# A change to a kernel

A Trainium2 kernel in raw Bass. Each change is traced through the code before it is run; then its result is given, and at the end why.

## The inputs

From the reference program:

~~~python
D_MODEL = 1024
BATCH = 1
SEQ = 256
DEPTH = 1
HEAD_DIM = 64
NSA_HEADS = 8
NSA_GROUPS = 2
NSA_HPG = NSA_HEADS // NSA_GROUPS
CMP_LEN = 32
CMP_STRIDE = 16
CMP_HIDDEN = 256
SEL_BLOCK = 64
SEL_TOPN = 16
WINDOW = 512
SB_HEADS = 8
Q_BLOCK = 128
ROPE_THETA = 10000.0
PEER_HEADS = 8
PEER_NKEYS = 128
PEER_N_EXPERTS = PEER_NKEYS * PEER_NKEYS
PEER_QDIM = 256
PEER_TOPK = 16
PEER_CHUNK = 128
EPS = 1e-6
NEG = -1e30
NSA_W = NSA_HEADS * HEAD_DIM
KV_W = NSA_GROUPS * HEAD_DIM
SB_W = SB_HEADS * HEAD_DIM
IN_WIDTH = NSA_W + 6 * KV_W + 3 * NSA_HEADS + 3 * SB_W + 2 * D_MODEL
kernel_name = "hybrid_nsa_stickbreaking_peer_block"
_drawn_inputs = setup_inputs
def setup_inputs(seed: int = 0) -> dict:
    key = jax.random.key(seed)
    ks = jax.random.split(key, 20)
    f = jnp.float32
    nrm = lambda k, shape, sc: jax.random.normal(k, shape, f) * sc
    L = DEPTH
    return {
        "x": nrm(ks[0], (BATCH, SEQ, D_MODEL), 1.0),
        "norm1_g": 1.0 + nrm(ks[1], (L, D_MODEL), 0.02),
        "w_in": nrm(ks[2], (L, D_MODEL, IN_WIDTH), D_MODEL ** -0.5),
        "q_norm_g": 1.0 + nrm(ks[3], (L, HEAD_DIM), 0.02),
        "k_norm_g": 1.0 + nrm(ks[4], (L, 3, HEAD_DIM), 0.02),
        "cmp_pos_k": nrm(ks[5], (L, CMP_LEN, HEAD_DIM), 0.1),
        "cmp_pos_v": nrm(ks[6], (L, CMP_LEN, HEAD_DIM), 0.1),
        "cmp_k_w1": nrm(ks[7], (L, CMP_LEN * HEAD_DIM, CMP_HIDDEN), (CMP_LEN * HEAD_DIM) ** -0.5),
        "cmp_k_w2": nrm(ks[8], (L, CMP_HIDDEN, HEAD_DIM), CMP_HIDDEN ** -0.5),
        "cmp_v_w1": nrm(ks[9], (L, CMP_LEN * HEAD_DIM, CMP_HIDDEN), (CMP_LEN * HEAD_DIM) ** -0.5),
        "cmp_v_w2": nrm(ks[10], (L, CMP_HIDDEN, HEAD_DIM), CMP_HIDDEN ** -0.5),
        "w_branch_nsa": nrm(ks[11], (L, NSA_W, D_MODEL), NSA_W ** -0.5),
        "w_branch_sb": nrm(ks[12], (L, SB_W, D_MODEL), SB_W ** -0.5),
        "w_out": nrm(ks[13], (L, D_MODEL, D_MODEL), D_MODEL ** -0.5),
        "norm2_g": 1.0 + nrm(ks[14], (L, D_MODEL), 0.02),
        "peer_w_query": nrm(ks[15], (L, D_MODEL, PEER_HEADS * PEER_QDIM), D_MODEL ** -0.5),
        "peer_subkeys": nrm(ks[16], (L, 2, PEER_NKEYS, PEER_QDIM // 2), (PEER_QDIM // 2) ** -0.5),
        "peer_u": nrm(ks[17], (L, PEER_N_EXPERTS, D_MODEL), D_MODEL ** -0.5),
        "peer_v": nrm(ks[18], (L, PEER_N_EXPERTS, D_MODEL), 0.5),
    }
def setup_inputs(seed=0):
    import zlib
    import numpy as np
    out = dict(_drawn_inputs(seed))
    spreads = {}
    factors = {'q_norm_g': 4.612, 'k_norm_g': 5.526, 'cmp_pos_k': 2.995}
    for name, (base, spread) in spreads.items():
        noise = np.random.default_rng([zlib.crc32(name.encode()), seed]).standard_normal(out[name].shape)
        drawn = base * np.exp(spread * noise) if base else spread * noise
        out[name] = __import__('jax').numpy.asarray(drawn.astype(out[name].dtype))
    for name, factor in factors.items():
        out[name] = (out[name] * factor).astype(out[name].dtype)
    return out
~~~

## The kernel

This version passes the check below. Parts that the changes do not touch are left out, as marked.

~~~python
from contextlib import ExitStack
import numpy as np
import concourse.bass as bass
from concourse import mybir
F32 = mybir.dt.float32
F32R = mybir.dt.float32r
U32 = mybir.dt.uint32
ALU = mybir.AluOpType
ACT = mybir.ActivationFunctionType
AXX = mybir.AxisListType.X
P = 128
D = 1024
T = 256
TB = T // P
KT = D // P
HD = 64
NH = 8
NG = 2
NC_ = (T - 32) // 16 + 1
CL = 32
CH = 256
TOPK = 16
NK = 128
NBLK = 128
EPS = 1e-6
NEG = -1e30
SCALE = 0.125
T_KC, T_VC = 0, 1
T_KV, T_Q = (2, 3, 4, 5), (10, 11, 12, 13)
T_W1 = (6, 7, 8, 9, 14, 15, 16, 17)
T_QSB, T_KSB = 18, 22
T_VSB = 26
T_GATE = 30
T_BR = 46
T_WQ = 62
N_PRE = 78
N_ALL = N_PRE + 2 * NBLK
RING = 4
SPLIT = 3
UNROLL = 12
WARM = 3
ROUTER = 62
NGRP = T // 4
HALF = NBLK // 2
EARLY = 7
TILES_KEYS, TILES_PAIRS = 14, 25
TILES_NUMBERS = ROUTER - 2 - TILES_KEYS - TILES_PAIRS
PARAMS = dict(g2=8, qg=64, kgc=64, kgs=128, posk=16, posv=16, w2k=128, w2v=128, subk=256, gw=192)
CONSTS = dict(cos=128, sin=128, cosc=64, sinc=64, tri=128, ones=128, mask=384 + 2 * NC_, msb=384, hasc=1, fold=32)
KEPT = dict(ident=128, iota=128, iota16=16, g1=8)
def offsets(table):
    out, at = {}, 0
    for k, n in table.items():
        out[k] = (at, n)
        at += n
    return out, at
PAR, NPAR = offsets(PARAMS)
CST, NCST = offsets(CONSTS)
KEP, NKEP = offsets(KEPT)
def build(nc, x_d, wpre_d, u_d, v_d, par_d, cst_d, kep_d, out_d):
    with ExitStack() as ctx:
        def sb(name, shape, dt=F32):
            return ctx.enter_context(nc.sbuf_tensor(name, shape, dt))
        def sem(name):
            return ctx.enter_context(nc.semaphore(name))
        bank = [ctx.enter_context(nc.psum_tensor(f"bank{i}", [P, 512], F32)) for i in range(8)]
        u_bank = (bank[5], bank[3], bank[4])
        q_bank = [(bank[a], bank[b]) for a, b in ((1, 2), (4, 5), (1, 2), (4, 5), (1, 2), (0, 3), (4, 5), (1, 2))]
        big = sb("big", [P, NBLK * T])
        raw = sb("raw", [P, RING, 1024])
        hi = sb("hi", [P, SPLIT, 1024], F32R)
        lo = sb("lo", [P, SPLIT, 1024], F32R)
        xhi = sb("xhi", [P, 8, T], F32R)
        xlo = sb("xlo", [P, 8, T], F32R)
        auxh = sb("auxh", [P, SPLIT * T], F32R)
        auxl = sb("auxl", [P, SPLIT * T], F32R)
        kep = sb("kep", [P, NKEP])
        eT = sb("eT", [P, 3, T])
        gw2 = sb("gw2", [P, T, 2], F32R)
        same = sb("same", [P, 2, 4, HALF])
        oneA = sb("oneA", [P, 2, 4, 2, HALF], F32R)
        gsum = sb("gsum", [P, HALF, 4])
        oneB = sb("oneB", [P, 2, 4, P], F32R)
        flatA, flatB = (oneA[:, :, :, :, :].rearrange("p q t r k -> p (q t r k)"),
                        oneB[:, :, :, :].rearrange("p q t k -> p (q t k)"))
        flatG = gw2[:, :, :].rearrange("p t r -> p (t r)")
        ohi = [flat[:, z * T:(z + 1) * T] for flat, n in ((flatB, 4), (auxh, 3), (flatG, 1)) for z in range(n)]
        olo = [flat[:, z * T:(z + 1) * T] for flat, n in ((flatA, 4), (auxl, 3)) for z in range(n)] + [flatG[:, T:2 * T]]
        out_parts = ((0, 4, flatB, flatA), (4, 3, auxh[:, :], auxl[:, :]), (7, 1, flatG[:, 0:T], flatG[:, T:2 * T]))
        mixh, mixl = xhi[:, 0:2, :], xlo[:, 0:2, :]
        xq = [flat[:, 2 * z * T:2 * (z + 1) * T] for flat, n in ((flatB, 2), (flatA, 2), (auxh, 1), (auxl, 1), (flatG, 1))
              for z in range(n)]
        xqh = [two[:, 0:T] for two in xq] + [auxh[:, 2 * T:3 * T]]
        xql = [two[:, T:2 * T] for two in xq] + [auxl[:, 2 * T:3 * T]]
        gwh, gwl = (gw2[:, :, :].rearrange("p t r -> p (t r)")[:, z * 192:(z + 1) * 192] for z in range(2))
        out_parts_v = ((0, 0, 512), (0, 512, 512), (1, 0, 512), (1, 512, 512))
        at = [0]
        def carve(n, start=None):
            if start is not None:
                at[0] = start
            a = at[0]
            at[0] += n
            assert at[0] <= NBLK * T
            return big[:, a:a + n]
        h = carve(TB * D).rearrange("p (b d) -> p b d", b=TB)
        par = carve(NPAR)
        cst = carve(NCST)
        def pv(k):
            a, n = PAR[k]
            return par[:, a:a + n]
        def cv_(k):
            a, n = CST[k]
            return cst[:, a:a + n]
        ident = kep[:, KEP["ident"][0]:KEP["ident"][0] + P]
        iota = kep[:, KEP["iota"][0]:KEP["iota"][0] + P]
        iota16 = kep[:, KEP["iota16"][0]:KEP["iota16"][0] + 16]
        g1 = kep[:, KEP["g1"][0]:KEP["g1"][0] + 8]
        xs = carve(TB * D).rearrange("p (b d) -> p b d", b=TB)
        st = carve(64)
        eps = carve(1)
        gcq, gsq = (carve(128).rearrange("p (b d) -> p b d", b=2) for _ in range(2))
        gck, gsk = (carve(256).rearrange("p (b s d) -> p b s d", b=2, s=2) for _ in range(2))
        gcc, gsc = carve(64), carve(64)
        nrm_at = at[0]
        nrm_n, nrm_a, nrm_b, nrm_q, nrm_c = carve(512), carve(512), carve(512), carve(512), carve(128)
        qrot = carve(1024).rearrange("p (b c) -> p b c", b=2)
        krdup = carve(1024).rearrange("p (b s c) -> p b s c", b=2, s=4)
        kcd = carve(256)
        vsw = carve(512).rearrange("p (b c) -> p b c", b=2)
        vcs = carve(128)
        qT = carve(1024).rearrange("p (a t) -> p a t", a=4)
        kT = carve(1024).rearrange("p (a t) -> p a t", a=4)
        kcT = carve(32).rearrange("p (g c) -> p g c", g=2)
        qsbT = carve(1024).rearrange("p (a t) -> p a t", a=4)
        ksbT = carve(1024).rearrange("p (a t) -> p a t", a=4)
        vsb = carve(1024).rearrange("p (b c) -> p b c", b=2)
        ghid = carve(120)
        zeros = carve(2 * CH)
        hidn = zeros[0:30, :]
        gsig = carve(48)
        gexpT = carve(T)[0:24, :]
        ggate = carve(48).rearrange("p (h c) -> p h c", c=6)
        sm = [z.rearrange("p (i c) -> p i c", i=2)
              for z in (carve(2 * 828), xs.rearrange("p b d -> p (b d)")[:, 0:2 * 828])]
        att = carve(4 * 32).rearrange("p (q i c) -> p q i c", q=2, i=2)
        pT = (carve(1024), qrot.rearrange("p b c -> p (b c)"))
        stick_x, stick_l = (carve(768).rearrange("p (i c) -> p i c", i=2) for _ in range(2))
        stick_p, stick_m = (big[:, nrm_at + 768 * z:nrm_at + 768 * (z + 1)].rearrange("p (i c) -> p i c", i=2)
                            for z in range(2))
        stick_a = krdup.rearrange("p b s c -> p (b s c)")[:, 0:768].rearrange("p (i c) -> p i c", i=2)
        z_bank = (bank[2], bank[1])
        gates_at = at[0]
        gates = carve(4096).rearrange("p (a t) -> p a t", a=16)
        stok = big[:, gates_at:gates_at + 962]
        hparts = gates[:, 4:6, :]
        oT = carve(2048).rearrange("p (a t) -> p a t", a=8)
        mrg = carve(2 * 768).rearrange("p (q c) -> p q c", q=2)
        rB = qrot[:, 0, 0:T]
        xn = krdup.rearrange("p b s c -> p (b s c)")[:, 0:2 * T].rearrange("p (q t) -> p q t", q=2)
        qst = cst[:, 0:1024].rearrange("p (q c) -> p q c", q=2)
        w1 = carve(8 * 1024, start=24576).rearrange("p (n c) -> p n c", n=8)
        sc = carve(4096, start=23040)
        tkv, tki = carve(512), carve(512)
        cval = carve(256)
        caf, cbf = carve(256), carve(256)
        i1f, i2f = carve(256), carve(256)
        gwt = carve(256)
        stg2 = [carve(256) for _ in range(2)]
        stg = [carve(256) for _ in range(4)]
        eqt = [[carve(256) for _ in range(2)] for _ in range(2)]
        key_at = tki.bitcast(U32)
        pair_row, pair_col = caf.bitcast(U32), cbf.bitcast(U32)
        smx = carve(32)
        rs2 = carve(2)
        assert at[0] <= NBLK * T
        loaded = [sem(f"tile_loaded{i}") for i in range(RING)]
        par_in = sem("par_in")
        cst_in = sem("cst_in")
# ... lines 179 to 182 left out
        hi_done = sem("hi_done")
        lo_done = sem("lo_done")
        tile_used = sem("tile_used")
        dve_step = sem("dve_step")
        act_step = sem("act_step")
        N = {}
        def S(name):
            if name not in N:
                N[name] = sem(name)
            return N[name]
        def is_split(n):
            return n not in T_W1
        def splits(n):
            return n - sum(w < n for w in T_W1)
        def slot(n):
            return splits(n) % SPLIT
        def slot_user(n):
            m = n - 1
            while not is_split(m) or splits(m) > splits(n) - SPLIT:
                m -= 1
            return m
        def branch_tile(i):
            return T_BR + max(2 * i - 1, 0)
        def out_tile(i):
            return T_BR + min(2 * i + 2, 15)
        def mix_splits(i):
            first = branch_tile(i) + SPLIT
            return range(first, first + (1 if i == 0 else 3 if i == 7 else 2))
        def each_tile(eng, count, body):
            steps = count // UNROLL
            if steps > 1:
                with eng.Fori(0, steps) as i:
                    for j in range(UNROLL):
                        body(i, j)
                for j in range(count - steps * UNROLL):
                    body(steps, j)
            else:
                for j in range(count):
                    body(0, j)
        block = ctx.enter_context(nc.Block())
        @block.sync
        def _(sp):
            for f in range(2):
                c = slice(f * 512, (f + 1) * 512)
                sp.dma_start(h[:, 0, c], x_d[0:P, c]).then_inc(x0_in[f], 16)
            for f in range(2):
                c = slice(f * 512, (f + 1) * 512)
                sp.dma_start(h[:, 1, c], x_d[P:2 * P, c]).then_inc(x1_in[f], 16)
            def load(slot, src):
                sp.dma_start(raw[:, slot, :], src).then_inc(loaded[slot], 16)
            load(0, wpre_d[0])
            load(1, wpre_d[1])
            sp.dma_start(par, par_d).then_inc(par_in, 16)
            load(2, wpre_d[2])
            sp.dma_start(cst, cst_d).then_inc(cst_in, 16)
            load(3, wpre_d[3])
            w1_between = {5: (0, 1), 10: (2,), 11: (3,), 12: (4, 5), 13: (6, 7)}
            for n in range(RING, T_QSB + RING):
                if is_split(n):
                    sp.wait_ge(lo_done, splits(n) - RING + 1)
                    load(splits(n) % RING, wpre_d[n])
                for z in w1_between.get(n, ()):
                    sp.dma_start(w1[:, z, :], wpre_d[T_W1[z]]).then_inc(w1_in[z], 16)
            def stream(src, first, at_, count):
                def one(i, j):
                    sp.wait_ge(lo_done, i * UNROLL + splits(first + at_ + j - RING + 1))
                    load(splits(first + at_ + j) % RING,
                         src[bass.ds(i * UNROLL + (at_ + j), 1)].rearrange("a p c -> (a p) c"))
                each_tile(sp, count, one)
            begin = T_QSB + RING
            stream(wpre_d, 0, begin, T_WQ + 8 - begin)
            sp.wait_ge(S("h_sum"), 2 * TB)
            for b in range(TB):
                sp.dma_start(out_d[b * P:(b + 1) * P, :], h[:, b, :]).then_inc(S("h_saved"), 16)
            stream(wpre_d, 0, T_WQ + 8, N_PRE - T_WQ - 8)
            stream(u_d, N_PRE, 0, NBLK)
            stream(v_d, N_PRE + NBLK, 0, HALF)
            sp.wait_ge(S("h_saved"), 16 * TB)
            sp.wait_ge(tile_used, N_PRE + NBLK + T // 32)
            for b in range(TB):
                sp.dma_start(h[:, b, :], out_d[b * P:(b + 1) * P, :]).then_inc(S("h_back"), 16)
            stream(v_d, N_PRE + NBLK, HALF, HALF)
            for z, (b, c, w) in enumerate(out_parts_v):
                sp.wait_ge(S("out_ready"), z + 1)
                sp.dma_start(out_d[b * P:(b + 1) * P, c:c + w], h[:, b, c:c + w]).then_inc(S("stored"), 16)
            sp.wait_ge(S("stored"), 16 * len(out_parts_v))
        @block.tensor
        def _(pe):
            def need(n):
                pe.wait_ge(hi_done, splits(n + 1))
                pe.wait_ge(lo_done, splits(n + 1))
            def tposed(n, out):
                need(n)
                s = slot(n)
                for k in range(KT):
                    xh, xl = (xhi[:, k, :], xlo[:, k, :]) if n < T_WQ else (xqh[k], xql[k])
                    wh, wl = hi[:, s, k * P:(k + 1) * P], lo[:, s, k * P:(k + 1) * P]
                    pe.matmul(out, wh, xh, start=(k == 0), stop=False)
                    pe.matmul(out, wh, xl, start=False, stop=False)
                    m = pe.matmul(out, wl, xh, start=False, stop=(k == KT - 1))
                m.then_inc(tile_used, 1)
            def two_tiles_x_high_first(n, out, low_out, m, out_m, low_out_m, x_ready, both_m=None):
                need(n)
                xx = [(xhi[:, k, :], xlo[:, k, :]) if n < T_WQ else (xqh[k], xql[k]) for k in range(KT)]
                s, sm = slot(n), slot(m)
                own_low = low_out is not out
                def x_low(k):
                    pe.wait_ge(S("xlo_ready"), x_ready + k + 1)
                    return pe.matmul(low_out, hi[:, s, k * P:(k + 1) * P], xx[k][1], start=own_low and k == 0,
                                     stop=(k == KT - 1), skip_group_check=True)
                for k, (xh, _) in enumerate(xx):
                    pe.wait_ge(S("xhi_ready"), x_ready + k + 1)
                    pe.matmul(out, hi[:, s, k * P:(k + 1) * P], xh, start=(k == 0), stop=False, skip_group_check=True)
                    pe.matmul(out, lo[:, s, k * P:(k + 1) * P], xh, start=False, stop=own_low and k == KT - 1,
                              skip_group_check=True)
                for k in range(4):
                    x_low(k)
                pe.wait_ge(hi_done, splits(m + 1))
                if own_low:
                    pe.matmul(both_m, hi[:, sm, 0:P], xq[0], start=True, stop=False, skip_group_check=True)
                for k, (xh, _) in enumerate(xx):
                    if k or not own_low:
                        pe.matmul(out_m, hi[:, sm, k * P:(k + 1) * P], xh, start=(k == 0), stop=False,
                                  skip_group_check=True)
                for k in range(4, KT):
                    done = x_low(k)
                done.then_inc(tile_used, 1)
                for k, (_, xl) in enumerate(xx):
                    if k or not own_low:
                        pe.matmul(low_out_m, hi[:, sm, k * P:(k + 1) * P], xl, start=False,
                                  stop=own_low and k == KT - 1, skip_group_check=True)
                pe.wait_ge(lo_done, splits(m + 1))
                for k, (xh, _) in enumerate(xx):
                    done = pe.matmul(out_m, lo[:, sm, k * P:(k + 1) * P], xh, start=False, stop=(k == KT - 1),
                                     skip_group_check=True)
                done.then_inc(tile_used, 1)
            def tposed_low_last(n, out):
                s = slot(n)
                pe.wait_ge(hi_done, splits(n + 1))
                xx = [(xhi[:, k, :], xlo[:, k, :]) if n < T_WQ else (xqh[k], xql[k]) for k in range(KT)]
                for k, (xh, xl) in enumerate(xx):
                    wh = hi[:, s, k * P:(k + 1) * P]
                    pe.matmul(out, wh, xh, start=(k == 0), stop=False)
                    pe.matmul(out, wh, xl, start=False, stop=False)
                pe.wait_ge(lo_done, splits(n + 1))
                for k, (xh, _) in enumerate(xx):
                    m = pe.matmul(out, lo[:, s, k * P:(k + 1) * P], xh, start=False, stop=(k == KT - 1))
                m.then_inc(tile_used, 1)
            def query_tile(n, out):
                need(n)
                s = slot(n)
                for k in range(KT):
                    wh, wl = hi[:, s, k * P:(k + 1) * P], lo[:, s, k * P:(k + 1) * P]
                    if k < len(xq):
                        pe.matmul(out, wh, xq[k], start=(k == 0), stop=False, skip_group_check=True)
                    else:
                        pe.matmul(out[:, 0:T], wh, xqh[k], start=False, stop=False, skip_group_check=True)
                        pe.matmul(out[:, T:2 * T], wh, xql[k], start=False, stop=True, skip_group_check=True)
                    m = pe.matmul(out[:, 0:T], wl, xqh[k], start=False, stop=(k == KT - 1), skip_group_check=True)
                m.then_inc(tile_used, 1)
            def normal(n, i, outs):
                need(n)
                s = slot(n)
                for b in range(TB):
                    for kk in range(2):
                        k = 2 * i + kk
                        wh, wl = hi[:, s, kk * 512:kk * 512 + 512], lo[:, s, kk * 512:kk * 512 + 512]
                        xh, xl = xhi[:, k, b * P:(b + 1) * P], xlo[:, k, b * P:(b + 1) * P]
# ... lines 351 to 354 left out
            def transpose_x():
                for b, ks in ((0, range(7)), (1, range(2)), (0, range(7, KT)), (1, range(2, KT))):
                    pe.wait_ge(S("xs_ready"), b + 1)
                    for k in ks:
                        m = pe.matmul(bank[4 + k // 2][:, (k % 2) * T + b * P:(k % 2) * T + (b + 1) * P],
                                      h[:, b, k * P:(k + 1) * P], xs[:, b, 0:P], start=True, stop=True)
                        if b and k % 2:
                            m.then_inc(S("xT_ready"), 1)
            def transpose_h():
                for k in range(KT):
                    if k % 4 == 0:
                        pe.wait_ge(S("h_sum"), TB * (k // 4 + 1))
                    for b in range(TB):
                        m = pe.transpose(bank[4 + k // 2][:, (k % 2) * T + b * P:(k % 2) * T + (b + 1) * P],
                                         h[:, b, k * P:(k + 1) * P], ident)
                    if k % 2:
                        m.then_inc(S("xT_ready"), 1)
            def rstd_rows():
                pe.wait_ge(S("xs_ready"), 3)
                for b in range(TB):
                    m = pe.matmul(bank[0][:, b * P:(b + 1) * P], cv_("ones"), xs[:, b, 0:P], start=True, stop=True)
                m.then_inc(S("rB_ready"), 1)
# ... lines 377 to 404 left out
            def gate_logits_T():
                pe.wait_ge(S("gn_exp"), 1)
                pe.wait_ge(S("tok"), 2)
                for b in range(TB):
                    m = pe.transpose(bank[3][:, 32 * b:32 * b + 24], gexpT[:, b * P:(b + 1) * P], ident[0:24, 0:24])
                m.then_inc(S("gnT_ready"), 1)
# ... lines 411 to 420 left out
            def qksb_tile(j):
                tposed(T_QSB + j, bank[(0, 3)[j // 2 % 2]][:, j % 2 * T:(j % 2 + 1) * T])
# ... lines 423 to 502 left out
            def gate_tile(g):
                if g:
                    pe.wait_ge(S("gate_exp"), g)
                else:
                    pe.wait_ge(S("kcT_out"), 1)
                tposed(T_GATE + g, bank[0][:, 0:T])
# ... lines 509 to 526 left out
            def log_sums(p):
                pe.wait_ge(S("l_masked"), p + 1)
                for i in range(2):
                    L = stick_l[:, i, :]
                    pe.matmul(z_bank[i][:, 0:T], cv_("tri"), L[:, 0:T], start=True, stop=False)
                    pe.matmul(z_bank[i][:, P:T], cv_("ones"), L[:, T:384], start=False, stop=True)
                    m = pe.matmul(z_bank[i][:, T:384], cv_("tri"), L[:, T:384], start=True, stop=True)
                m.then_inc(S("after"), 1)
# ... lines 535 to 656 left out
            def loop_need(i, n):
                pe.wait_ge(hi_done, i * UNROLL + splits(n + 1))
                pe.wait_ge(lo_done, i * UNROLL + splits(n + 1))
# ... lines 660 to 697 left out
            def g_and_u(i, j):
                g_group(i, j, 0)
                u_tile(i, j, HALF)
# ... lines 701 to 719 left out
            def last_two():
                for b, c, w in out_parts_v:
                    for j in (NBLK - 2, NBLK - 1):
                        n = V0 + j
# ... lines 724 to 729 left out
                        for st_, (a_, w_) in enumerate(((wh, hi), (wh, lo), (wl, hi))):
                            m = pe.matmul(bank[2 * b + c // 512][:, c % 512:c % 512 + w], a_, w_[:, s, c:c + w],
                                          start=False, stop=(j == NBLK - 1 and st_ == 2), skip_group_check=True)
                    m.then_inc(S("sum_ready"), 1)
            def g_and_v(i, j):
                g_group(i, j, NGRP + 1)
                v_tile(i, j, 1)
# ... lines 737 to 742 left out
        def _(act):
            own = [0]
            def link(ins):
                own[0] += 1
                ins.then_inc(act_step, 1)
                act.wait_ge(act_step, own[0])
            def split_hi(n):
                act.wait_ge(loaded[splits(n) % RING], 16 * (splits(n) // RING + 1))
                if n >= SPLIT:
                    act.wait_ge(tile_used, slot_user(n) + 1)
                act.activation(hi[:, slot(n), :], raw[:, splits(n) % RING, :], ACT.Copy).then_inc(hi_done, 1)
            def squares(b):
                act.activation(xs[:, b, :], h[:, b, :], ACT.Square, accum_out=st[:, b:b + 1]).then_inc(S("sq"), 1)
            def rstd(u, v):
                act.wait_ge(S("var"), u)
                link(act.activation(v, v, ACT.Ln))
                act.activation(v, v, ACT.Exp, scale=-0.5).then_inc(S("rs"), 1)
            def x_hi(k, which):
                act.wait_ge(S("xT_ready"), (which * KT + k) // 2 + 1)
                act.activation(xhi[:, k, :] if which == 0 else xqh[k], bank[4 + k // 2][:, (k % 2) * T:(k % 2 + 1) * T],
                               ACT.Copy, scale=(g1 if which == 0 else pv("g2"))[:, k:k + 1]).then_inc(S("xhi_ready"), 1)
            def xn_hi(k):
                act.wait_ge(S("xn"), k + 1)
                act.activation(xhi[:, k, :], xn[:, k % 2, :], ACT.Copy).then_inc(S("xn_hi"), 1)
            LN_EXP, GELU = "natural_log_exp_and_others", "gelu_apprx_tanh_and_others"
# ... lines 768 to 805 left out
            def hidden_parts(w):
                act.wait_ge(tile_used, T_W1[4 * w + 3] + 1)
                act.activation(hparts[:, w, :], bank[1 + w][:, 0:CH], ACT.Copy).then_inc(S("hid_parts"), 1)
# ... lines 809 to 831 left out
            def qksb_out(i):
                act.wait_ge(tile_used, T_QSB + 2 * i + 2)
                dst = (qsbT if i < 2 else ksbT)[:, 2 * (i % 2):2 * (i % 2) + 2, :]
                act.activation(dst, bank[(0, 3)[i % 2]][:, :].rearrange("p (a t) -> p a t", a=2), ACT.Copy,
                               scale=SCALE if i < 2 else 1.0).then_inc(S("qksb_out"), 1)
# ... lines 837 to 868 left out
            def softplus(p):
                act.wait_ge(S("z_ready"), p + 1)
                if p:
                    act.wait_ge(S("z_read"), p)
                for i in range(2):
                    link(act.activation(stick_p[:, i, :], z_bank[i][:, 0:384], ACT.Abs))
                link(act.activation(stick_p, stick_p, ACT.Exp, scale=-1.0))
                act.activation(stick_p, stick_p, ACT.Ln, bias=1.0).then_inc(S("softplus"), 1)
            def gate_exp(g):
                act.wait_ge(tile_used, T_GATE + g + 1)
                act.activation(gates[:, g, :], bank[0][:, 0:T], ACT.Exp,
                               scale=-1.0).then_inc(S("gate_exp"), 1)
            def exps(p, i):
                act.wait_ge(S("negmax"), p + 1)
                for c, (c0, w_) in enumerate(((0, P), (P, T), (414, P), (414 + P, T), (384, NC_), (384 + NC_, NC_))):
                    x_ = sm[p % 2][:, i, c0:c0 + w_]
                    m = act.activation(x_, x_, ACT.Exp, bias=att[:, p % 2, i, 6 + c:7 + c], scale=SCALE,
                                       accum_out=att[:, p % 2, i, 12 + c:13 + c])
                m.then_inc(S("exped"), 1)
            def pT_out(p, i):
                act.wait_ge(S("pT"), 2 * p + i + 1)
                if p:
                    act.wait_ge(S("onsa"), p)
                for br in range(2):
                    act.activation(pT[i][:, 384 * br:384 * (br + 1)], bank[6 + br][:, 0:384],
                                   ACT.Copy).then_inc(S("pT_out"), 1)
            def osb_out(p):
                act.wait_ge(S("osb"), p + 1)
                act.activation(oT.rearrange("p (k a) t -> p k a t", k=2)[:, :, p, :],
                               bank[3][:, :].rearrange("p (k t) -> p k t", k=2), ACT.Copy).then_inc(S("osb_out"), 1)
# ... lines 899 to 926 left out
            def gate_sigmoid(i):
                two = gates.rearrange("p (r a) t -> p r a t", r=2)[:, :, i, :]
                if i == 0:
                    act.wait_ge(S("gate_exp"), 16)
                link(act.activation(two, two, ACT.Ln, bias=1.0))
                act.activation(two, two, ACT.Exp, scale=-1.0).then_inc(S("gate_sig"), 1)
# ... lines 933 to 950 left out
            def query_low(i, p_):
                act.activation(qst[:, i % 2, p_ * T:(p_ + 1) * T], q_bank[i][p_][:, T:2 * T],
                               ACT.Copy).then_inc(S("q_low"), 1)
            def sc_out(j):
                act.wait_ge(S("key_scores"), j + 1)
                dst = sc.rearrange("p (b h s k) -> p h s b k", b=2, h=8, s=2)[:, j]
                act.activation(dst, bank[6 + j % 2][:, :].rearrange("p (s b k) -> p s b k", s=2, b=2),
                               ACT.Copy).then_inc(S("sc_out"), 1)
# ... lines 959 to 978 left out
            def loop_hi(i, n):
                act.wait_ge(loaded[splits(n) % RING], i * (16 * (UNROLL // RING)) + 16 * (splits(n) // RING + 1))
                act.wait_ge(tile_used, i * UNROLL + (n - SPLIT + 1))
                act.activation(hi[:, slot(n), :], raw[:, splits(n) % RING, :], ACT.Copy).then_inc(hi_done, 1)
            def gelu_pair(i, j, base):
                if (base + j) % 2:
                    act.wait_ge(tile_used, i * UNROLL + (N_PRE + base + j + 1))
                    act.activation(big[:, bass.ds(i * (UNROLL * T) + (base + j - 1) * T, 2 * T)],
                                   u_bank[(base + j) // 2 % 3][:, :], ACT.Gelu_apprx_tanh).then_inc(S("bank45_read"), 1)
            def squares_b(i, j, base):
                g = base + j
                if g >= 2:
                    act.wait_ge(S("g_ready"), i * UNROLL + (g - 1))
                for t in range(4):
                    i2 = eT[:, 1, bass.ds(i * (4 * UNROLL) + (4 * (g % NGRP) + t), 1)]
                    m = act.activation(oneB[:, g % 2, t, :], iota, ACT.Square, bias=i2, scale=-1.0)
                m.then_inc(S("dist_sq"), 1)
            def relu_b(i, j, base):
                g = base + j
                act.wait_ge(S("dist_sq"), i * UNROLL + (g + 1))
                act.activation(oneB[:, g % 2, :, :], oneB[:, g % 2, :, :].bitcast(F32), ACT.Relu, bias=1.0,
                               scale=-1.0).then_inc(S("oneB_ready"), 1)
            def w_hi(i, b):
                s = (V0 + b) % SPLIT
                act.activation(auxh[:, s * T:(s + 1) * T], big[:, bass.ds(i * (UNROLL * T) + b * T, T)],
                               ACT.Copy).then_inc(S("whi_done"), 1)
            def w_hi_tokens(b, tb, done):
                c0 = (V0 + b) % SPLIT * T + tb * P
                act.activation(auxh[:, c0:c0 + P], big[:, b * T + tb * P:b * T + (tb + 1) * P],
                               ACT.Copy).then_inc(S(done), 1)
            def u_step(i, j):
                loop_hi(i, N_PRE + j + SPLIT)
                gelu_pair(i, j, 0)
            def u_step_g(i, j):
                squares_b(i, j, 2)
                loop_hi(i, N_PRE + HALF + j + SPLIT)
                relu_b(i, j, 2)
                gelu_pair(i, j, HALF)
            act.preload_act_table_set(GELU)
            act.wait_ge(S("h_saved"), 16 * TB)
            each_tile(act, ROUTER - 2, u_step)
            act.preload_act_table_set(LN_EXP)
            act.wait_ge(S("router_d"), 1)
            for b in range(TB):
                of_b = gwt[:, b * P:(b + 1) * P]
                m = act.activation(of_b, of_b, ACT.Exp, scale=rs2[:, b:b + 1])
            m.then_inc(S("router_exp"), 1)
            act.preload_act_table_set(GELU)
            for j in range(ROUTER - 2, ROUTER):
                loop_hi(0, N_PRE + j + SPLIT)
            act.wait_ge(S("bank67_read"), 2)
            act.activation(gw2[:, :, 0], eT[:, 2, :], ACT.Copy).then_inc(S("gw2_hi"), 1)
            gelu_pair(0, ROUTER - 1, 0)
            for j in range(ROUTER, HALF):
                squares_b(0, j - ROUTER, 0)
                loop_hi(0, N_PRE + j + SPLIT)
                relu_b(0, j - ROUTER, 0)
                gelu_pair(0, j, 0)
            each_tile(act, HALF - 2, u_step_g)
            act.wait_ge(S("weighed"), 1 + NGRP // 2)
            w_hi_tokens(0, 0, "whi_tokens")
            loop_hi(0, N_PRE + 2 * HALF - 2 + SPLIT)
            squares_b(0, 0, NGRP)
            relu_b(0, 0, NGRP)
            act.wait_ge(S("weighed"), 1 + NGRP)
            w_hi_tokens(0, 1, "whi_done")
            for b in range(1, SPLIT - 1):
                w_hi(0, b)
            squares_b(0, 1, NGRP)
            relu_b(0, 1, NGRP)
            gelu_pair(0, HALF - 1, HALF)
            loop_hi(0, N_PRE + NBLK - 1 + SPLIT)
            def v_step_g(i, j):
                squares_b(i, j, NGRP + 2)
                w_hi(i, j + SPLIT - 1)
                relu_b(i, j, NGRP + 2)
                loop_hi(i, V0 + j + SPLIT)
            def v_step(i, j):
                loop_hi(i, V0 + HALF + j + SPLIT)
                w_hi(i, HALF + j + SPLIT)
            each_tile(act, HALF - SPLIT, v_step_g)
            squares_b(0, HALF - 1, NGRP)
            w_hi(0, HALF - 1)
            relu_b(0, HALF - 1, NGRP)
            loop_hi(0, V0 + HALF)
            loop_hi(0, V0 + HALF + 1)
            act.wait_ge(S("weighed"), 1 + NGRP + NGRP // 2)
            w_hi_tokens(HALF, 0, "whi_tokens")
            act.wait_ge(S("weighed"), 1 + 2 * NGRP)
            w_hi_tokens(HALF, 1, "whi_done")
            w_hi(0, HALF + 1)
            loop_hi(0, V0 + HALF + 2)
            w_hi(0, HALF + 2)
            each_tile(act, HALF - SPLIT, v_step)
        @block.vector
        def _(dve):
            own = [0]
            def link(ins):
                own[0] += 1
                ins.then_inc(dve_step, 1)
                dve.wait_ge(dve_step, own[0])
            def split_lo(n):
                dve.wait_ge(hi_done, splits(n + 1))
                dve.tensor_tensor(lo[:, slot(n), :], raw[:, splits(n) % RING, :], hi[:, slot(n), :].bitcast(F32),
                                  ALU.subtract).then_inc(lo_done, 1)
            def sharpen(v, y, t):
                link(dve.tensor_tensor(t, y, y, ALU.mult))
                link(dve.tensor_tensor(t, t, v, ALU.mult))
                link(dve.tensor_scalar(t, t, -0.5, 1.5, ALU.mult, ALU.add))
                link(dve.tensor_tensor(y, y, t, ALU.mult))
            def var(ssq, v, y, n):
                link(dve.tensor_scalar(v, ssq, 1.0 / n, EPS, ALU.mult, ALU.add))
                dve.tensor_copy(y, v).then_inc(S("var"), 1)
            def norm_block(b):
                v, y, t = (st[:, c + b:c + b + 1] for c in (2, 8, 4))
                first, second = (st[:, 6 + 10 * b + f:7 + 10 * b + f] for f in range(2))
                dve.wait_ge(S("sq_half"), 2 * b + 1)
                dve.tensor_scalar(st[:, 12 + b:13 + b], first, 1.0 / D, EPS, ALU.mult, ALU.add).then_inc(S("part"), 1)
                dve.wait_ge(S("sq_half"), 2 * b + 2)
                dve.wait_ge(S("part"), b + 1)
                dve.tensor_scalar(v, second, 1.0 / D, st[:, 12 + b:13 + b], ALU.mult, ALU.add).then_inc(S("var0"), 1)
                dve.wait_ge(S("var0"), b + 1)
                dve.wait_ge(S("rs0"), b + 1)
                link(dve.scalar_tensor_tensor(t, v, y, y, ALU.mult, ALU.mult))
                link(dve.tensor_scalar(t, t, -0.5, 1.5, ALU.mult, ALU.add))
                if b == 0:
                    dve.wait_ge(kep_in, 16)
                dve.tensor_scalar(xs[:, b, 0:P], ident, y, t, ALU.mult, ALU.mult).then_inc(S("xs_ready"), 1)
            def norm_x():
                dve.wait_ge(S("sq"), 2)
                dve.wait_ge(S("xlo_ready"), KT)
                var(st[:, 0:2], st[:, 2:4], st[:, 8:10], D)
                dve.wait_ge(S("rs"), 4)
                sharpen(st[:, 2:4], st[:, 8:10], st[:, 4:6])
                for b in range(TB):
                    m = dve.tensor_scalar(xs[:, b, 0:P], ident, st[:, 8 + b:9 + b], None, ALU.mult)
                m.then_inc(S("xs_ready"), 1)
            def x_lo(k, which):
                dve.wait_ge(S("xhi_ready"), which * KT + 2 * (k // 2) + 2)
                xh, xl = (xhi[:, k, :], xlo[:, k, :]) if which == 0 else (xqh[k], xql[k])
                dve.scalar_tensor_tensor(xl, bank[4 + k // 2][:, (k % 2) * T:(k % 2 + 1) * T],
                                         (g1 if which == 0 else pv("g2"))[:, k:k + 1],
                                         xh.bitcast(F32), ALU.mult, ALU.subtract).then_inc(S("xlo_ready"), 1)
            dve.memset(zeros, 0.0).then_inc(S("zeros"), 1)
            dve.memset(eps, EPS).then_inc(S("eps"), 1)
            for b in range(TB):
                norm_block(b)
            split_lo(0)
            for k in range(KT):
                x_lo(k, 0)
            split_lo(1)
            dve.wait_ge(par_in, 16)
            dve.wait_ge(cst_in, 16)
            tok = stok[:, 0:960].rearrange("p (w j g c) -> p w j g c", w=2, j=16, g=2)
            def windows(w):
                dve.wait_ge(tile_used, w + 1)
                pos = pv("posk" if w == 0 else "posv")
                for g in range(NG):
                    for l2 in range(2):
                        src = bank[3 * w][g * HD:(g + 1) * HD, l2:T]
                        win = bass.AP(src.tensor, src.offset, [list(src.ap[0]), [2, 16], [16, NC_]])
                        r = slice(l2 * HD, (l2 + 1) * HD)
                        m = dve.tensor_tensor(tok[r, w, :, g, :], win,
                                              pos[r, :].unsqueeze(2).broadcast_to([HD, 16, NC_]), ALU.add)
                m.then_inc(S("tok"), 1)
            cosT = cv_("cos").rearrange("p (b d) -> p b d", b=2)
            sinT = cv_("sin").rearrange("p (b d) -> p b d", b=2)
            def tables(b):
                for dst_c, dst_s, g_ in [(gcq[:, b, :], gsq[:, b, :], pv("qg"))] + [
                        (gck[:, b, s, :], gsk[:, b, s, :], pv("kgs")[:, s * HD:(s + 1) * HD]) for s in range(2)]:
                    dve.tensor_tensor(dst_c, cosT[:, b, :], g_, ALU.mult)
                    dve.tensor_tensor(dst_s[:, 0:32], sinT[:, b, 0:32], g_[:, 32:64], ALU.mult)
                    m = dve.tensor_tensor(dst_s[:, 32:64], sinT[:, b, 32:64], g_[:, 0:32], ALU.mult)
                return m
            dve.memset(stok[:, 960:962], 0.0)
            split_lo(2)
            split_lo(3)
# ... lines 1156 to 1181 left out
            def heads(ap_, nh):
                return ap_.rearrange("p (a d) -> p a d", a=nh)
            def per_slot(tab, p_, rep):
                return tab.unsqueeze(2).broadcast_to([p_, tab.shape[1], rep, HD])
# ... lines 1186 to 1277 left out
            def stick_logs(p):
# ... lines 1279 to 1281 left out
                for i in range(2):
                    z_ = z_bank[i][:, 0:384]
                    dve.scalar_tensor_tensor(stick_x[:, i, :], z_, 0.0, stick_p[:, i, :], ALU.max, ALU.add)
                    m = dve.scalar_tensor_tensor(stick_m[:, i, :], z_, 0.0, stick_p[:, i, :], ALU.min, ALU.subtract)
                m.then_inc(S("z_read"), 1)
            def normalise(p, i):
# ... lines 1288 to 1372 left out
            def sc_out(j):
                dve.wait_ge(S("key_scores"), j + 1)
                dst = sc.rearrange("p (b h s k) -> p h s b k", b=2, h=8, s=2)[:, j]
                dve.tensor_copy(dst, bank[6 + j % 2][:, :].rearrange("p (s b k) -> p s b k", s=2, b=2)).then_inc(S("sc_out"), 1)
# ... lines 1377 to 1389 left out
            def loop_lo(i, n):
                dve.wait_ge(hi_done, i * UNROLL + splits(n + 1))
                dve.tensor_tensor(lo[:, slot(n), :], raw[:, splits(n) % RING, :], hi[:, slot(n), :].bitcast(F32),
                                  ALU.subtract).then_inc(lo_done, 1)
            def chains(ops):
                first = own[0]
                for k, op in enumerate(ops):
                    if k >= 2:
                        dve.wait_ge(dve_step, first + k - 1)
                    own[0] += 1
                    op().then_inc(dve_step, 1)
# ... lines 1401 to 1410 left out
            def spread(upto):
                while nxt_tile[0] < upto:
                    loop_lo(0, N_PRE + nxt_tile[0] + SPLIT)
                    nxt_tile[0] += 1
            def choose_keys(c):
                k2 = [slice((2 * c + p_) * 16, (2 * c + p_ + 1) * 16) for p_ in range(2)]
                chains(top16([(sc[:, (2 * c + p_) * P:(2 * c + p_ + 1) * P], tkv[:, k2[p_]], key_at[:, k2[p_]])
                              for p_ in range(2)], P))
# ... lines 1419 to 1450 left out
            def sum_picked(c):
                dve.wait_ge(S("picked"), 2 * (c + 1))
                for side, dst in enumerate((i1f, i2f)):
                    dve.tensor_reduce(dst[:, c * 16:c * 16 + 16], eq[c % 2][side], AXX, ALU.add).then_inc(S("key_numbers"), 1)
# ... lines 1455 to 1469 left out
            dve.wait_ge(S("router_exp"), 1)
            link(dve.tensor_reduce(smx[:, 0:16], g3, AXX, ALU.add))
            link(dve.reciprocal(smx[:, 16:32], smx[:, 0:16]))
            dve.tensor_tensor(g3, g3, smx[:, 16:32].unsqueeze(2).broadcast_to([P, 16, 16]), ALU.mult).then_inc(S("router"), 1)
            dve.wait_ge(S("keysT"), 1)
            dve.tensor_copy(eT[:, 0:2, :], bank[6][:, :].rearrange("p (w t) -> p w t", w=2)).then_inc(S("bank67_read"), 1)
            dve.wait_ge(S("bank67_read"), 1)
            by_block = big[:, :].rearrange("p (e t) -> p e t", t=T)
            def keys_equal(i, j, base):
                g = base + j
                e0 = 0 if g < NGRP else HALF
                if g >= 2:
                    dve.wait_ge(S("oneA_ready"), i * UNROLL + (g - 1))
                i1 = eT[:, 0, bass.ds(i * (4 * UNROLL) + 4 * (g % NGRP), 4)].unsqueeze(2).broadcast_to([P, 4, HALF])
                dve.tensor_tensor(same[:, g % 2, :, :], iota[:, e0:e0 + HALF].unsqueeze(1).broadcast_to([P, 4, HALF]),
                                  i1, ALU.is_equal).then_inc(S("same"), 1)
            def rows_a(i, j, base):
                g = base + j
                dve.wait_ge(S("same"), i * UNROLL + (g + 1))
                eq_ = same[:, g % 2, :, :].unsqueeze(2).broadcast_to([P, 4, 2, HALF])
                w_ = gw2[:, bass.ds(i * (4 * UNROLL) + 4 * (g % NGRP), 4), :].bitcast(F32)
                dve.tensor_tensor(oneA[:, g % 2, :, :, :], eq_, w_.unsqueeze(3).broadcast_to([P, 4, 2, HALF]),
                                  ALU.mult).then_inc(S("oneA_ready"), 1)
            def add_parts(i, j, base):
                g = base + j
                dve.wait_ge(S("g_ready"), i * UNROLL + (g + 1))
                dve.wait_ge(S("weighed"), i * UNROLL + (g + 1))
                parts = bank[6 + g % 2][:, :].rearrange("p (t r e) -> p e t r", t=4, r=2)
                dve.tensor_reduce(gsum[:, :, :], parts, AXX, ALU.add).then_inc(S("bank67_read"), 1)
            def weigh(i, j, base):
                g = base + j
                e0 = 0 if g < NGRP else HALF
                dve.wait_ge(S("bank67_read"), i * UNROLL + (g + 3))
                w4 = by_block[:, e0:e0 + HALF, bass.ds(i * (4 * UNROLL) + 4 * (g % NGRP), 4)]
                dve.tensor_tensor(w4, gsum[:, :, :], w4, ALU.mult).then_inc(S("weighed"), 1)
            keys_equal(0, 0, 0)
            dve.wait_ge(S("routerT"), 1)
            dve.tensor_copy(eT[:, 2, :], bank[7][:, 0:T]).then_inc(S("bank67_read"), 1)
            spread(ROUTER)
            dve.wait_ge(S("bank67_read"), 2)
            dve.wait_ge(S("gw2_hi"), 1)
            link(dve.tensor_tensor(gw2[:, :, 1], eT[:, 2, :], gw2[:, :, 0].bitcast(F32), ALU.subtract))
            rows_a(0, 0, 0)
            keys_equal(0, 1, 0)
            loop_lo(0, N_PRE + ROUTER + SPLIT)
            rows_a(0, 1, 0)
            keys_equal(0, 2, 0)
            for j in range(ROUTER + 1, HALF):
                loop_lo(0, N_PRE + j + SPLIT)
            dve.wait_ge(S("bank45_read"), NH + HALF // 2)
            dve.tensor_copy(gsum[:, 0, 0:1], eT[:, 2, 0:1]).then_inc(S("weighed"), 1)
            def group_step(i, j, base, keys=True, rows=True):
                add_parts(i, j, base)
                if keys:
                    keys_equal(i, j, base + 3)
                weigh(i, j, base)
                if rows:
                    rows_a(i, j, base + 2)
            def u_step_g(i, j):
                group_step(i, j, 0)
                loop_lo(i, N_PRE + HALF + j + SPLIT)
            each_tile(dve, NGRP - 4, u_step_g)
            for j in range(NGRP - 4, NGRP - 1):
                u_step_g(0, j)
            group_step(0, NGRP - 1, 0)
            V0 = N_PRE + NBLK
            add_parts(0, 0, NGRP)
            keys_equal(0, 0, NGRP + 3)
            dve.wait_ge(S("bank45_read"), NH + NBLK // 2)
            weigh(0, 0, NGRP)
            rows_a(0, 0, NGRP + 2)
            loop_lo(0, N_PRE + NBLK - 1 + SPLIT)
            def v_step_g(i, j):
                group_step(i, j, NGRP + 1)
                loop_lo(i, V0 + j + SPLIT)
            each_tile(dve, NGRP - 4, v_step_g)
            for j in range(NGRP - 4, NGRP - 1):
                group_step(0, j, NGRP + 1, keys=False, rows=j == NGRP - 4)
                loop_lo(0, V0 + j + SPLIT)
            loop_lo(0, V0 + NGRP - 1 + SPLIT)
            each_tile(dve, HALF - SPLIT, lambda i, j: loop_lo(i, V0 + HALF + j + SPLIT))
            dve.wait_ge(S("h_back"), 16 * TB)
            for z, (b, c, w) in enumerate(out_parts_v):
                dve.wait_ge(S("sum_ready"), z + 1)
                dve.tensor_tensor(h[:, b, c:c + w], h[:, b, c:c + w], bank[2 * b + c // 512][:, c % 512:c % 512 + w],
                                  ALU.add).then_inc(S("out_ready"), 1)
        @block.gpsimd
        def _(pool):
            msb = cv_("msb").unsqueeze(1).broadcast_to([P, 2, 384])
            for p in range(4):
                if p:
                    pool.wait_ge(S("z_read"), p + 1)
                    pool.wait_ge(S("after"), p)
                    pool.tensor_tensor(stick_l, stick_x, msb, ALU.mult).then_inc(S("l_masked"), 1)
                pool.wait_ge(S("x_exp"), p + 1)
                if p:
                    pool.wait_ge(S("osb"), p)
                pool.tensor_tensor(stick_a, stick_x, msb, ALU.mult).then_inc(S("a_ready"), 1)
            def xn_lo(k):
                pool.wait_ge(S("xn_hi"), k + 1)
                pool.tensor_tensor(xlo[:, k, :], xn[:, k % 2, :], xhi[:, k, :].bitcast(F32),
                                   ALU.subtract).then_inc(S("xn_lo"), 1)
            pool.wait_ge(S("rB"), 1)
            for k in range(KT):
                if k >= 2:
                    pool.wait_ge(S("xn_lo"), k - 1)
                pool.tensor_tensor(xn[:, k % 2, :], xqh[k].bitcast(F32), xql[k].bitcast(F32), ALU.add).then_inc(S("xn_sum"), 1)
                if k:
                    xn_lo(k - 1)
                pool.wait_ge(S("xn_sum"), k + 1)
                pool.tensor_tensor(xn[:, k % 2, :], xn[:, k % 2, :], rB, ALU.mult).then_inc(S("xn"), 1)
            xn_lo(KT - 1)
            pool.wait_ge(S("keys_chosen"), 1)
            for c in range(16):
                if c >= 4:
                    pool.wait_ge(S("pairs_chosen"), c - 3)
                s1 = tkv[:, c * 32:c * 32 + 16].unsqueeze(2).broadcast_to([P, 16, 16])
                s2 = tkv[:, c * 32 + 16:c * 32 + 32].unsqueeze(1).broadcast_to([P, 16, 16])
                pool.tensor_tensor(stg[c % 4].rearrange("p (a b) -> p a b", a=16), s1, s2,
                                   ALU.add).then_inc(S("pair_sums"), 1)
            for c in range(16):
                for side in range(2):
                    pool.wait_ge(S("placed"), 2 * c + side + 1)
                    e3 = eqt[c % 2][side].rearrange("p (k a) -> p k a", k=16)
                    at_ = c * 32 + 16 * side
                    pool.tensor_tensor(e3, e3, tki[:, at_:at_ + 16].unsqueeze(1).broadcast_to([P, 16, 16]),
                                       ALU.mult).then_inc(S("picked"), 1)
            V0 = N_PRE + NBLK
            def w_lo(i, b):
                s = (V0 + b) % SPLIT
                pool.wait_ge(S("whi_done"), i * UNROLL + (b + 1))
                pool.tensor_tensor(auxl[:, s * T:(s + 1) * T], big[:, bass.ds(i * (UNROLL * T) + b * T, T)],
                                   auxh[:, s * T:(s + 1) * T].bitcast(F32), ALU.subtract).then_inc(S("wlo_done"), 1)
            def w_lo_tokens(b, tb, ready, count, done):
                pool.wait_ge(S(ready), count)
                c0 = (V0 + b) % SPLIT * T + tb * P
                pool.tensor_tensor(auxl[:, c0:c0 + P], big[:, b * T + tb * P:b * T + (tb + 1) * P],
                                   auxh[:, c0:c0 + P].bitcast(F32), ALU.subtract).then_inc(S(done), 1)
            def w_lo_behind_rows(i, j):
                pool.wait_ge(S("oneA_ready"), i * UNROLL + (NGRP + SPLIT + j + 1))
                w_lo(i, SPLIT + j)
            w_lo_tokens(0, 0, "whi_tokens", 1, "wlo_tokens")
            w_lo_tokens(0, 1, "whi_done", 1, "wlo_done")
            for b in range(1, SPLIT):
                w_lo(0, b)
            each_tile(pool, HALF - SPLIT, w_lo_behind_rows)
            w_lo_tokens(HALF, 0, "whi_tokens", 2, "wlo_tokens")
            w_lo_tokens(HALF, 1, "whi_done", HALF + 1, "wlo_done")
            each_tile(pool, HALF - 1, lambda i, j: w_lo(i, HALF + 1 + j))
    return nc
def lay_out(a):
    f = np.float32
    win = a["w_in"][0]
    col = {}
    at = 0
    for name, n in (("q", 512), ("kc", 128), ("vc", 128), ("ks", 128), ("vs", 128), ("kw", 128), ("vw", 128),
                    ("gn", 24), ("qsb", 512), ("ksb", 512), ("vsb", 512), ("br", 2 * D)):
        col[name] = win[:, at:at + n]
        at += n
    assert at == win.shape[1]
    def stationary(w):
        return w.reshape(KT, P, -1, P).transpose(2, 1, 0, 3).reshape(-1, P, 1024)
    def moving(w):
        return w.reshape(4, 2, P, 512).transpose(0, 2, 1, 3).reshape(4, P, 1024)
    def compress(w):
        return w.reshape(4, 4, P, CH).transpose(0, 2, 1, 3).reshape(4, P, 1024)
    bn, bs, wo = a["w_branch_nsa"][0], a["w_branch_sb"][0], a["w_out"][0]
    both = np.concatenate([bn, bs], 0)
# ... lines 1638 to 1653 left out
    def put(name, x):
        at, n = PAR[name]
        par[:, at:at + n] = x
# ... lines 1657 to 1670 left out
    def put(name, x):
        at, n = CST[name]
        cst[:, at:at + n] = x
    half = HD // 2
    freqs = (f(10000.0) ** (-np.arange(half, dtype=f) / f(half))).astype(f)
    def table(pos):
        ang = pos.astype(f)[:, None] * freqs[None]
        c, s = np.cos(ang).astype(f), np.sin(ang).astype(f)
        return np.concatenate([c, c], 1), np.concatenate([-s, s], 1)
# ... lines 1680 to 1700 left out
def kernel(**inputs):
# ... lines 1702 to 1709 left out
    args = [nc.dram_tensor(k, x.shape, mybir.dt.from_np(x.dtype), kind="ExternalInput").ap() for k, x in arrays.items()]
    args.append(nc.dram_tensor("out_d", (T, D), F32, kind="ExternalOutput").ap())
    build(nc, *args)
    r = run_bass_kernel_spmd(nc, [arrays], core_ids=[0])
    return r.results[0]["out_d"].reshape(1, T, D)
~~~

## The check

Each version is built for the chip and then run in the instruction-level simulator with its race detector on. The run must end, and the outputs must be finite and agree with the reference within bounds. A version can fail by a data race, a semaphore race, a deadlock, NaN or inf, wrong values, a read of memory that it has not written, or a refusal by the build. The simulator fills memory that was never written with NaN and refuses most reads of bytes that still belong to an earlier tile.

## Change 1, to the kernel above

~~~diff
--- before.py
+++ after.py
@@ -262,10 +262,10 @@
             for b in range(TB):
                 sp.dma_start(h[:, b, :], out_d[b * P:(b + 1) * P, :]).then_inc(S("h_back"), 16)
             stream(v_d, N_PRE + NBLK, HALF, HALF)
-            for z, (b, c, w) in enumerate(out_parts_v):
+            for z, (b, c, w) in enumerate(out_parts_v[:3] + ((1, 512, 256),)):
                 sp.wait_ge(S("out_ready"), z + 1)
                 sp.dma_start(out_d[b * P:(b + 1) * P, c:c + w], h[:, b, c:c + w]).then_inc(S("stored"), 16)
-            sp.wait_ge(S("stored"), 16 * len(out_parts_v))
+            sp.wait_ge(S("stored"), 16 * (len(out_parts_v) + 1))
         @block.tensor
         def _(pe):
             def need(n):
@@ -1070,6 +1070,8 @@
             loop_hi(0, V0 + HALF + 2)
             w_hi(0, HALF + 2)
             each_tile(act, HALF - SPLIT, v_step)
+            act.wait_ge(S("out_ready"), 5)
+            act.dma_start(out_d[P:2 * P, 768:1024], h[:, 1, 768:1024]).then_inc(S("stored"), 16)
         @block.vector
         def _(dve):
             own = [0]
@@ -1549,8 +1551,8 @@
             loop_lo(0, V0 + NGRP - 1 + SPLIT)
             each_tile(dve, HALF - SPLIT, lambda i, j: loop_lo(i, V0 + HALF + j + SPLIT))
             dve.wait_ge(S("h_back"), 16 * TB)
-            for z, (b, c, w) in enumerate(out_parts_v):
-                dve.wait_ge(S("sum_ready"), z + 1)
+            for z, (b, c, w) in enumerate(out_parts_v[:3] + ((1, 512, 256), (1, 768, 256))):
+                dve.wait_ge(S("sum_ready"), min(z + 1, 4))
                 dve.tensor_tensor(h[:, b, c:c + w], h[:, b, c:c + w], bank[2 * b + c // 512][:, c % 512:c % 512 + w],
                                   ALU.add).then_inc(S("out_ready"), 1)
         @block.gpsimd
~~~

### Trace

1. The hunks.
 - SP tail: the store loop runs over `out_parts_v[:3] + ((1, 512, 256),)`, and the final wait on `stored` becomes `16 * (len(out_parts_v) + 1)`.
 - ACT tail: after the last `each_tile(act, HALF - SPLIT, v_step)`, a wait `out_ready >= 5` and a DMA of `h[:, 1, 768:1024]` to `out_d[P:2 * P, 768:1024]`, adding 16 to `stored`.
 - DVE tail: five additions instead of four, with the last block split at column 768; `sum_ready` is waited for at `min(z + 1, 4)`. Bank 3 is touched twice.

2. Coverage on SP. `out_parts_v` is (0,0,512), (0,512,512), (1,0,512), (1,512,512). The new list keeps the first three and stores (1,512,256), columns 512 to 767 of rows 128 to 255. ACT stores columns 768 to 1023 of the same rows. The two destinations touch at 768 without overlap, and every output element is stored once.

3. Count on `stored`. SP issues 4 DMAs, 64 in all. ACT issues one, 16 more. The wait is 16 × (4 + 1) = 80. Can a partial set of completions meet it? The Trainium skill (DMA: Bandwidth & Descriptors) warns that engine completions of DMAs sharing a semaphore can fill a count early. Here 80 is the sum of every increment, so one missing engine completion leaves it below 80. No intermediate value is waited for, and arrival order across the two queues is irrelevant.

4. DVE trips.
 - z=0: waits 1, reads `bank[0][:, 0:512]`, `out_ready` 1.
 - z=1: waits 2, bank 1, `out_ready` 2.
 - z=2: waits 3, bank 2, `out_ready` 3.
 - z=3: c=512, w=256, waits min(4,4)=4, `bank[2 + 1][:, 0:256]`, `out_ready` 4.
 - z=4: c=768, waits min(5,4)=4; 768 // 512 = 1 gives bank 3, and 768 % 512 = 256 gives columns 256:512.
 The operand widths are 256 on both sides, one PSUM input and one SBUF input, which is legal on VectorE.

5. Does PE supply four increments, and is bank 3 quiet then? In `last_two`, `m.then_inc(S("sum_ready"), 1)` stands after the j loop, once per part, so four in total (some of its lines are left out). The increment is attached to the part's last matmul, and matmuls complete in program order. Part 3 writes bank 3 over all 512 columns before its increment, so the z=4 read needs no fifth. At z=3 and z=4 PE has no later part to write. A wait for 5 would have hung; the `min` prevents it.

6. Which addition must each store see? SP at z=3 waits for `out_ready` 4: the addition on 512:768 has completed, and SP reads just those columns. DVE may be writing 768:1024 at that moment, which is disjoint. ACT waits for 5. Only DVE's five additions increment `out_ready`, so 5 means all are finished, including the writer of 768:1024. Nothing printed writes `h` afterwards.

7. `out_d` also holds saved `h` rows, so is the ACT write ordered after the reload that reads them? SP waits `h_saved` 32 and then issues the reload DMAs, each adding 16 to `h_back`. DVE waits `dve.wait_ge(S("h_back"), 16 * TB)`, 32, before any addition. Thus `out_ready` 5 follows both complete reloads, and ACT's store cannot reach the rows early. The earlier write to those rows is behind `h_saved`, which ACT itself also awaited.

8. Could ACT's new wait close a cycle? It is the last work on ACT. HALF − SPLIT is 61 = 5 × 12 + 1, so every `v_step`, including its `loop_hi` and `w_hi`, has been issued already. PE and DVE need nothing later from ACT. SP needs only the DMA, which follows `out_ready` 5, and that does not depend on SP's final wait. SP's own four stores wait for at most 4. The chain PE, DVE, ACT, SP is acyclic.

9. Legality and names. A DMA from the ACT queue is plain HWDGE, SBUF to DRAM, fp32 on both sides, 128 partitions with 1 KiB rows. `h`, `out_d`, `P` and `S` are visible in the enclosing function. The semaphore `stored` is named in the SP body first, and `out_ready` likewise, so neither is new. ACT's body may end with its DMA in flight, but SP holds until 80.

10. Weighing. Counts, columns and ordering all agree. The riskiest access is ACT's store of `h[:, 1, 768:1024]` over previously saved `out_d` rows; `act.wait_ge(S("out_ready"), 5)`, behind DVE's `h_back` wait, closes it. The parts of `last_two` left out are not altered. The forecast is that this version passes.

Verdict before the run: it passes the check (chance of passing: 93 in 100).

### Result

The version passed the check.

## Why change 1 passed

A near version failed with a data race:

~~~text
PsumBankConflict: PSUM bank conflict (core 0): DVE READ(bank3) and the earlier PE WRITE(bank3) both use PSUM bank 3, partitions 0-31, and nothing orders them: the earlier instruction is PE instruction #6840 and engine DVE is only synchronized with PE instructions through #6834.
Prior Instruction I-4513 :  PE Matmult out=[dt.float32@bank3_set+256:[[512, 128], [1, 256]]] in=[dt.float32r@hi_set+1792:[[3072, 128], [1, 256]], dt.float32r@auxl_set+128:[[768, 128], [1, 128]]] start_tensor_calc=False stop_tensor_calc=True tile_size=(128, 128) tile_position=(0, 0)  update:S[sum_ready]++1
[cut]
~~~

From that version to this one:

~~~diff
--- before.py
+++ after.py
@@ -94,5 +94,5 @@
         xql = [two[:, T:2 * T] for two in xq] + [auxl[:, 2 * T:3 * T]]
         gwh, gwl = (gw2[:, :, :].rearrange("p t r -> p (t r)")[:, z * 192:(z + 1) * 192] for z in range(2))
-        out_parts_v = ((0, 0, 512), (0, 512, 512), (1, 0, 512), (1, 512, 256), (1, 768, 256))
+        out_parts_v = ((0, 0, 512), (0, 512, 512), (1, 0, 512), (1, 512, 512))
         at = [0]
         def carve(n, start=None):
@@ -263,8 +263,8 @@
                 sp.dma_start(h[:, b, :], out_d[b * P:(b + 1) * P, :]).then_inc(S("h_back"), 16)
             stream(v_d, N_PRE + NBLK, HALF, HALF)
-            for z, (b, c, w) in enumerate(out_parts_v):
+            for z, (b, c, w) in enumerate(out_parts_v[:3] + ((1, 512, 256),)):
                 sp.wait_ge(S("out_ready"), z + 1)
                 sp.dma_start(out_d[b * P:(b + 1) * P, c:c + w], h[:, b, c:c + w]).then_inc(S("stored"), 16)
-            sp.wait_ge(S("stored"), 16 * len(out_parts_v))
+            sp.wait_ge(S("stored"), 16 * (len(out_parts_v) + 1))
         @block.tensor
         def _(pe):
@@ -1071,4 +1071,6 @@
             w_hi(0, HALF + 2)
             each_tile(act, HALF - SPLIT, v_step)
+            act.wait_ge(S("out_ready"), 5)
+            act.dma_start(out_d[P:2 * P, 768:1024], h[:, 1, 768:1024]).then_inc(S("stored"), 16)
         @block.vector
         def _(dve):
@@ -1550,6 +1552,6 @@
             each_tile(dve, HALF - SPLIT, lambda i, j: loop_lo(i, V0 + HALF + j + SPLIT))
             dve.wait_ge(S("h_back"), 16 * TB)
-            for z, (b, c, w) in enumerate(out_parts_v):
-                dve.wait_ge(S("sum_ready"), z + 1)
+            for z, (b, c, w) in enumerate(out_parts_v[:3] + ((1, 512, 256), (1, 768, 256))):
+                dve.wait_ge(S("sum_ready"), min(z + 1, 4))
                 dve.tensor_tensor(h[:, b, c:c + w], h[:, b, c:c + w], bank[2 * b + c // 512][:, c % 512:c % 512 + w],
                                   ALU.add).then_inc(S("out_ready"), 1)
~~~

The likeliest break is bank 3, which DVE now reads twice. The rule, from the PSUM skill page and the message, is that two engines need an order per bank and quadrant, even for disjoint columns. `last_two` on PE still loops over the four-part `out_parts_v`, so the matmuls of (1, 512, 512) fill bank 3 before its one `then_inc(S("sum_ready"), 1)`. `dve.wait_ge(S("sum_ready"), min(z + 1, 4))` holds both the z=3 and the z=4 read for that fourth increment. PE has no later part.

The near version put the split into `out_parts_v` itself, so PE had a fifth part too. The message shows PE #6840 writing bank 3 from column 256, width 256, with `update:S[sum_ready]++1`, while DVE reading bank 3 is synchronized only through #6834. The gap of six equals one part's matmuls, two j times three operand pairs. So the reader is likely DVE's z=3 read of columns 0:256 after `sum_ready` 4, unordered with the fifth part's matmuls. Keeping `out_parts_v` at four parts and splitting only the DVE, SP and ACT side removes that write. On a chip the skill page describes such overlap as an error; the near version was not run there.

The trace in hindsight. The forecast was right. Step 5 decided it: four `sum_ready` increments, the fourth after all of bank 3 is written, with no later PE part. Recounted: 5 × 16 = 80 on `stored`, 61 = 5 × 12 + 1, and 768 % 512 = 256 all hold. Step 5 leans on `last_two`, partly left out; its loop header, matmul and increment are printed, and the pass agrees. The result also agrees with steps 7 and 8 on the reload order and on the absence of a cycle in the simulator.

To carry over. When a shared list of output parts is split finer, check every engine that loops over it: if the PE writes the halves of one PSUM bank as separate parts, a reader of the first half needs an order against the writes of the second half too, where they share a quadrant: either it waits for them, or the PE waits for the reader before it writes them.
